# A change to a kernel

A Trainium2 kernel in Tile. Each change is traced through the code before it is run; then its result is given, and at the end why.

## The reference

~~~python
import jax, jax.numpy as jnp
from jax import lax
import numpy as np
D_MODEL = 1024
BATCH = 1
SEQ = 1024
DEPTH = 2
N_CONV_LAYERS = DEPTH // 2
N_MLA_LAYERS = DEPTH - N_CONV_LAYERS
CONV_WIDTH = 3
V_HEAD_DIM = 128
N_HEADS = D_MODEL // V_HEAD_DIM
QK_NOPE_DIM = 128
QK_ROPE_DIM = 64
KV_LORA_RANK = D_MODEL // 4
Q_LORA_RANK = 3 * D_MODEL // 8
D_FF = -(-8 * D_MODEL // (3 * 256)) * 256
ROPE_THETA = 10000.0
RMS_EPS = 1e-6
Q_BLOCK = 128
kernel_name = "yoco_shortconv_mla_hybrid"
def rms_norm(x, g):
    xf = x.astype(jnp.float32)
    y = xf * lax.rsqrt(jnp.mean(xf * xf, axis=-1, keepdims=True) + RMS_EPS)
    return (y * g.astype(jnp.float32)).astype(x.dtype)
def rope_tables(positions):
    inv_freq = ROPE_THETA ** (-jnp.arange(0, QK_ROPE_DIM, 2, dtype=jnp.float32) / QK_ROPE_DIM)
    ang = positions.astype(jnp.float32)[..., None] * inv_freq
    return jnp.cos(ang), jnp.sin(ang)
def apply_rope(x, cos, sin):
    cos = cos.astype(x.dtype)
    sin = sin.astype(x.dtype)
    x1, x2 = jnp.split(x, 2, axis=-1)
    return jnp.concatenate([x1 * cos - x2 * sin, x1 * sin + x2 * cos], axis=-1)
def short_conv_mixer(h, w_in, conv_w, w_out):
    s = h.shape[1]
    u = h @ w_in
    gate_b, gate_c, val = jnp.split(u, 3, axis=-1)
    z = gate_c * val
    zp = jnp.pad(z, ((0, 0), (CONV_WIDTH - 1, 0), (0, 0)))
    conv = sum(conv_w[k] * zp[:, k:k + s] for k in range(CONV_WIDTH))
    return (gate_b * conv) @ w_out
def swiglu_ffn(h, w13, w2):
    g, u = jnp.split(h @ w13, 2, axis=-1)
    return (jax.nn.silu(g) * u) @ w2
def shared_mla_kv(h, kv_norm_g, w_dkv, kv_latent_norm_g, w_ukv, cos, sin):
    b, s, _ = h.shape
    hn = rms_norm(h, kv_norm_g)
    ckv = hn @ w_dkv
    c_lat = rms_norm(ckv[..., :KV_LORA_RANK], kv_latent_norm_g)
    k_pe = apply_rope(ckv[..., KV_LORA_RANK:], cos, sin)
    kv = (c_lat @ w_ukv).reshape(b, s, N_HEADS, QK_NOPE_DIM + V_HEAD_DIM)
    k_nope, v = kv[..., :QK_NOPE_DIM], kv[..., QK_NOPE_DIM:]
    return k_nope, k_pe, v
def causal_block_attention(q_nope, q_pe, k_nope, k_pe, v):
    b, s = q_nope.shape[:2]
    nb = s // Q_BLOCK
    qn = q_nope.reshape(b, nb, Q_BLOCK, N_HEADS, QK_NOPE_DIM).transpose(1, 0, 2, 3, 4)
    qr = q_pe.reshape(b, nb, Q_BLOCK, N_HEADS, QK_ROPE_DIM).transpose(1, 0, 2, 3, 4)
    starts = jnp.arange(nb, dtype=jnp.int32) * Q_BLOCK
    k_idx = jnp.arange(s, dtype=jnp.int32)
    scale = (QK_NOPE_DIM + QK_ROPE_DIM) ** -0.5
    neg = jnp.finfo(jnp.float32).min
    def one_block(args):
        qn_b, qr_b, start = args
        sc = (jnp.einsum('bqhd,bkhd->bhqk', qn_b, k_nope)
              + jnp.einsum('bqhr,bkr->bhqk', qr_b, k_pe))
        sc = sc.astype(jnp.float32) * scale
        q_idx = start + jnp.arange(Q_BLOCK, dtype=jnp.int32)
        mask = k_idx[None, :] <= q_idx[:, None]
        p = jax.nn.softmax(jnp.where(mask, sc, neg), axis=-1).astype(v.dtype)
        return jnp.einsum('bhqk,bkhd->bqhd', p, v)
    out = lax.map(one_block, (qn, qr, starts))
    return out.transpose(1, 0, 2, 3, 4).reshape(b, s, N_HEADS, V_HEAD_DIM)
def mla_mixer(h, w_dq, q_norm_g, w_uq, w_o, k_nope, k_pe, v, cos_h, sin_h):
    b, s, _ = h.shape
    cq = rms_norm(h @ w_dq, q_norm_g)
    q = (cq @ w_uq).reshape(b, s, N_HEADS, QK_NOPE_DIM + QK_ROPE_DIM)
    q_nope = q[..., :QK_NOPE_DIM]
    q_pe = apply_rope(q[..., QK_NOPE_DIM:], cos_h, sin_h)
    attn = causal_block_attention(q_nope, q_pe, k_nope, k_pe, v)
    return attn.reshape(b, s, N_HEADS * V_HEAD_DIM) @ w_o
def setup_inputs(seed: int = 0) -> dict:
    key = jax.random.key(seed)
    ks = iter(jax.random.split(key, 32))
    f32 = jnp.float32
    res_scale = (2 * DEPTH) ** -0.5
    def w(shape, fan_in, extra=1.0):
        return jax.random.normal(next(ks), shape, f32) * (fan_in ** -0.5) * extra
    def gain(shape):
        return 1.0 + 0.02 * jax.random.normal(next(ks), shape, f32)
    na, nm = N_CONV_LAYERS, N_MLA_LAYERS
    x = jax.random.normal(next(ks), (BATCH, SEQ, D_MODEL), f32)
    positions = jnp.broadcast_to(jnp.arange(SEQ, dtype=jnp.int32), (BATCH, SEQ))
    return {
        "x": x,
        "positions": positions,
        "conv_norm_g": gain((na, D_MODEL)),
        "conv_w_in": w((na, D_MODEL, 3 * D_MODEL), D_MODEL),
        "conv_w": w((na, CONV_WIDTH, D_MODEL), CONV_WIDTH),
        "conv_w_out": w((na, D_MODEL, D_MODEL), D_MODEL, res_scale),
        "conv_ffn_norm_g": gain((na, D_MODEL)),
        "conv_ffn_w13": w((na, D_MODEL, 2 * D_FF), D_MODEL),
        "conv_ffn_w2": w((na, D_FF, D_MODEL), D_FF, res_scale),
        "kv_norm_g": gain((D_MODEL,)),
        "w_dkv": w((D_MODEL, KV_LORA_RANK + QK_ROPE_DIM), D_MODEL),
        "kv_latent_norm_g": gain((KV_LORA_RANK,)),
        "w_ukv": w((KV_LORA_RANK, N_HEADS * (QK_NOPE_DIM + V_HEAD_DIM)), KV_LORA_RANK),
        "mla_norm_g": gain((nm, D_MODEL)),
        "mla_w_dq": w((nm, D_MODEL, Q_LORA_RANK), D_MODEL),
        "mla_q_norm_g": gain((nm, Q_LORA_RANK)),
        "mla_w_uq": w((nm, Q_LORA_RANK, N_HEADS * (QK_NOPE_DIM + QK_ROPE_DIM)), Q_LORA_RANK),
        "mla_w_o": w((nm, N_HEADS * V_HEAD_DIM, D_MODEL), N_HEADS * V_HEAD_DIM, res_scale),
        "mla_ffn_norm_g": gain((nm, D_MODEL)),
        "mla_ffn_w13": w((nm, D_MODEL, 2 * D_FF), D_MODEL),
        "mla_ffn_w2": w((nm, D_FF, D_MODEL), D_FF, res_scale),
        "final_norm_g": gain((D_MODEL,)),
    }
def reference(x, positions,
              conv_norm_g, conv_w_in, conv_w, conv_w_out,
              conv_ffn_norm_g, conv_ffn_w13, conv_ffn_w2,
              kv_norm_g, w_dkv, kv_latent_norm_g, w_ukv,
              mla_norm_g, mla_w_dq, mla_q_norm_g, mla_w_uq, mla_w_o,
              mla_ffn_norm_g, mla_ffn_w13, mla_ffn_w2,
              final_norm_g):
    cos, sin = rope_tables(positions)
    cos_h, sin_h = cos[:, :, None, :], sin[:, :, None, :]
    h = x
    k_nope = k_pe = v = None
    for i in range(DEPTH):
        if i < N_CONV_LAYERS:
            h = h + short_conv_mixer(rms_norm(h, conv_norm_g[i]), conv_w_in[i], conv_w[i], conv_w_out[i])
            h = h + swiglu_ffn(rms_norm(h, conv_ffn_norm_g[i]), conv_ffn_w13[i], conv_ffn_w2[i])
        else:
            if i == N_CONV_LAYERS:
                k_nope, k_pe, v = shared_mla_kv(h, kv_norm_g, w_dkv, kv_latent_norm_g, w_ukv, cos, sin)
            j = i - N_CONV_LAYERS
            h = h + mla_mixer(rms_norm(h, mla_norm_g[j]), mla_w_dq[j], mla_q_norm_g[j], mla_w_uq[j],
                              mla_w_o[j], k_nope, k_pe, v, cos_h, sin_h)
            h = h + swiglu_ffn(rms_norm(h, mla_ffn_norm_g[j]), mla_ffn_w13[j], mla_ffn_w2[j])
    return rms_norm(h, final_norm_g)
_drawn_inputs = setup_inputs
def setup_inputs(seed=0):
    import zlib
    import numpy as np
    out = dict(_drawn_inputs(seed))
    spreads = {}
    factors = {'conv_norm_g': 3.21,
     'conv_ffn_norm_g': 6.997,
     'kv_norm_g': 8.0,
     'kv_latent_norm_g': 8.0,
     'mla_norm_g': 8.0,
     'mla_q_norm_g': 8.0,
     'mla_ffn_norm_g': 23.564,
     'final_norm_g': 8.724}
    for name, (base, spread) in spreads.items():
        noise = np.random.default_rng([zlib.crc32(name.encode()), seed]).standard_normal(out[name].shape)
        drawn = base * np.exp(spread * noise) if base else spread * noise
        out[name] = __import__('jax').numpy.asarray(drawn.astype(out[name].dtype))
    for name, factor in factors.items():
        out[name] = (out[name] * factor).astype(out[name].dtype)
    return out
~~~

## The kernel

This version passes the check below. Parts that the changes do not touch are left out, as marked.

~~~python
from contextlib import ExitStack
import numpy as np
import concourse.bass as bass
import concourse.tile as tile
from concourse import mybir
from concourse._compat import with_exitstack
F32 = mybir.dt.float32
F32R = mybir.dt.float32r
I32 = mybir.dt.int32
AF = mybir.ActivationFunctionType
ALU = mybir.AluOpType
AX = mybir.AxisListType
P = 128
S = 1024
D = 1024
KD = D // P
DFF = 2816
KF = DFF // P
# ... lines 19 to 41 left out
def trunk(ctx, tc, aps, out):
    nc = tc.nc
    A = aps
    const = ctx.enter_context(tc.tile_pool(name="const", bufs=1))
    slots = ctx.enter_context(tc.tile_pool(name="slots", bufs=1))
    phase = {}
    def enter(name):
# ... lines 49 to 51 left out
        phase["pool"] = phase["stack"].enter_context(tc.tile_pool(name=name, bufs=1))
    def enter_psum(two, one):
# ... lines 54 to 56 left out
        phase["psum"] = phase["pstack"].enter_context(tc.tile_pool(name="ps", bufs=1, space=bass.MemoryType.PSUM))
        phase["ps"] = (two, one)
    small = ctx.enter_context(tc.tile_pool(name="small", bufs=2))
    dram = ctx.enter_context(tc.tile_pool(name="dram", bufs=1, space=bass.MemoryType.DRAM))
    NSLOT = 30
    def slot(name, dt=F32, shape=None):
        return slots.tile(shape or [P, S], dt, name=name, tag="act", bufs=NSLOT)
    tmp = lambda name, shape=None, dt=F32: slot(name, dt, shape)
    def raw_tile(name):
        return slots.tile([P, S], F32, name=name, tag="raw", bufs=5)
    def hi_tile(name):
        return slots.tile([P, S], F32R, name=name, tag="whi", bufs=4)
    def lo_tile(name):
        return slots.tile([P, S], F32R, name=name, tag="wlo", bufs=4)
    def pslot(name, tag, bufs, dt=F32, shape=None):
        return phase["pool"].tile(shape or [P, S], dt, name=name, tag=tag, bufs=bufs)
# ... lines 73 to 76 left out
    def ps2(name):
        return phase["psum"].tile([P, S], F32, name=name, tag="ps2", bufs=phase["ps"][0])
    def ps1(name):
        return phase["psum"].tile([P, 512], F32, name=name, tag="ps1", bufs=phase["ps"][1])
    def move(dst, src):
        nc.gpsimd.dma_start(dst, src)
    def split(hi, lo, src, gain=None, eng=None):
        if gain is None:
            nc.scalar.copy(out=hi, in_=src)
# ... lines 86 to 106 left out
    def gemm(ps, wh, wl, xh, xl, kc, first=True, last=True):
        ps = halves_of(ps)
        hs = [slice(0, 512), slice(512, S)]
        for i, k in enumerate(kc):
            st, en = first and i == 0, last and i == len(kc) - 1
            for q in range(2):
                nc.tensor.matmul(ps[q], lhsT=wh(k), rhs=xh(k)[:, hs[q]], start=st, stop=False)
# ... lines 114 to 117 left out
    def three(ps, wh, wl, xh, xl, st, en):
        nc.tensor.matmul(ps, lhsT=wh, rhs=xh, start=st, stop=False)
# ... lines 120 to 122 left out
    ones = const.tile([P, P], F32, name="ones")
    nc.vector.memset(ones, 1.0)
# ... lines 125 to 129 left out
    nc.scalar.dma_start(ident, A["ident"])
    col, r0 = {}, 0
    for nm in ("conv_norm_g", "conv_w", "conv_ffn_norm_g", "kv_norm_g", "mla_norm_g", "kv_latent_norm_g",
               "mla_q_norm_g", "mla_ffn_norm_g", "final_norm_g"):
        a = A[nm]
# ... lines 135 to 140 left out
        col[nm] = r0
        r0 += n
    cmask = const.tile([P, P], F32, name="cmask")
    nc.gpsimd.dma_start(cmask, A["cmask"])
    def gcol(nm, k):
        return vec[:, col[nm] + k:col[nm] + k + 1]
# ... lines 147 to 153 left out
    def rsqrt(sums, nt, dim):
        var = small.tile([P, KD], F32, name="var")[:, :nt]
        nc.vector.tensor_scalar(var, sums, 1.0 / dim, EPS, ALU.mult, ALU.add)
        r = small.tile([P, KD], F32, name="r")[:, :nt]
        nc.scalar.activation(r, var, AF.Sqrt)
        nc.vector.reciprocal(r, r)
        e = small.tile([P, KD], F32, name="e")[:, :nt]
# ... lines 161 to 163 left out
        rs = small.tile([P, KD], F32, name="rs", bufs=3)[:, :nt]
        nc.vector.tensor_tensor(rs, r, e, ALU.mult)
        return rs
    def token_sums(blocks):
        sp = ps1("sp")
        for tb, parts in enumerate(blocks):
            for i, a in enumerate(parts):
                nc.tensor.matmul(sp[:, tb:tb + 1], lhsT=a, rhs=ones[:, 0:1], start=i == 0, stop=i == len(parts) - 1)
# ... lines 172 to 178 left out
    def bcast(dg, n):
        out = []
        for q in range(n):
            rp = ps1("rp")
            nc.tensor.matmul(rp, lhsT=ones, rhs=dg[:, q * 512:(q + 1) * 512], start=True, stop=True)
            out.append(rp)
        return out
    def diag(new, sums, nt, dim=D):
        dg = new("dg")[:, :nt * P]
        diagonals(dg, rsqrt(sums, nt, dim), nt)
# ... lines 189 to 193 left out
    st = Stream()
    hd = dram.tile([KD, P, S], F32, name="hd")
    md = {"conv": dram.tile([KD, P, S], F32, name="md_conv")}
    for nm in ("f1", "f2"):
        md[nm] = dram.tile([7, KF // 2, P, 512], F32, name="md_" + nm)
        md[nm + "w"] = dram.tile([4, (KF // 2 + 1) // 2, P, S], F32, name="mw_" + nm)
    class Steps:
        def __init__(self):
            self.pe, self.pre, self.post = [], {}, {}
        def add(self, fn):
            self.pe.append(fn)
            return len(self.pe) - 1
        def before(self, n, *fns):
            self.pre.setdefault(max(n, 0), []).extend(fns)
        def after(self, n, *fns):
            self.post.setdefault(n, []).extend(fns)
        def run(self):
            end = max([len(self.pe)] + [n + 1 for n in (*self.pre, *self.post)])
            with tc.manual_schedule():
                for n in range(end):
                    for fn in self.pre.get(n, ()):
                        fn()
                    if n < len(self.pe):
                        self.pe[n]()
                    for fn in self.post.get(n, ()):
                        fn()
    class Operand:
        def __init__(self, gname):
            self.gname, self.raw, self.X, self.late = gname, {}, {}, []
        def block(self, f, t, kk, R):
            b = slot("xraw")
            for c in range(2):
                k = f * 4 + 2 * kk + c
                nc.vector.scalar_tensor_tensor(b[:, c * 512:(c + 1) * 512], st.h[k][:, t * 512:(t + 1) * 512],
# ... lines 228 to 230 left out
        def flush(self):
            while self.late:
                self.late.pop(0)()
        def part(self, name, kk, b):
            hi, lo = slot("xh", F32R), slot("xl", F32R)
            nc.scalar.copy(out=hi, in_=b)
# ... lines 237 to 272 left out
    class Quad:
# ... lines 274 to 311 left out
        def evict(self, name):
            b = self.bank.pop(name)
            add = lambda o, a: nc.vector.tensor_tensor(o, b, a, ALU.add)
            if name == 1:
                self.C1 = work("c1")
                nc.scalar.copy(out=self.C1[:, 512:], in_=b)
# ... lines 318 to 336 left out
        def add(self, steps, op, name):
# ... lines 338 to 340 left out
            if name == 3:
                for j, fn in enumerate(self.done):
                    steps.after(n + 1 + j, lambda fn=fn: fn(self.C1, self.C2))
            return n
    FILL = 7
    def up(steps, quads, op):
        head, n0 = quads[:FILL], len(steps.pe)
        a, b = quads[:2]
        n = {}
        for x, i in [(a, 1), (b, 1), (a, 2), (b, 2), *((x, i) for x in head[2:] for i in (1, 2)),
                     *((x, i) for i in (5, 6, 7, 4, 3) for x in (a, b)),
                     *((x, i) for x in quads[2:] for i in ((5, 6, 7, 4, 3) if x in head else (1, 2, 5, 6, 7, 4, 3)))]:
            n[x, i] = x.add(steps, op, i)
        for x in head:
            steps.before(n[x, 1] - 9, x.load_a)
            steps.before(n[x, 1] - 2, x.pair)
        for x in quads:
            n5 = n[x, 5]
            if x in head:
                steps.before(n5 - 9, x.load_a, x.load_b)
            else:
                steps.before(n5 - 11, x.load_a)
                steps.before(n5 - 10, x.load_b)
                steps.before(n5 - 5, x.pair)
            e = 0 if x.eng is nc.vector else 1
            steps.before(n5 - 3 - e, x.sum3, x.sum1)
            steps.before(n5 - 2, lambda x=x: x.half(5))
            steps.before(n[x, 6] - 2, x.sum2, lambda x=x: x.half(6))
            steps.before(n[x, 7] - 2, lambda x=x: x.half(7))
            steps.before(n[x, 4] - 2, lambda x=x: x.half(4))
            steps.before(n[x, 3] - 2, x.sum4, lambda x=x: x.half(3))
        return n0
    def load_h(order):
        for n in order:
            st.h[n] = slot("h")
            nc.sync.dma_start(st.h[n], hd[n])
    def complete(n, t, final, keep=True):
        final(n, t)
        if t and keep:
            nc.sync.dma_start(hd[n], st.h[n])
    class Plain:
        def __init__(self, steps, wv, groups, x, final):
            self.ends = []
            for t in range(2):
                for cb in range(2):
                    self.product(steps, wv, groups, x, final, t, cb)
        def product(self, steps, wv, groups, x, final, t, cb):
            banks = []
            for g, ks in enumerate(groups):
# ... lines 390 to 397 left out
                for c in range(len(ks)):
                    def run(box=box, g=g, c=c, ks=ks):
                        if g == 0 and c == 0:
                            banks.extend(ps1("pl") for _ in range(4))
                        wh, wl = box["w"]
                        xh, xl = x.get(t, g, c)
                        for q in range(4):
                            ws = slice(c * 512 + q * P, c * 512 + (q + 1) * P)
                            three(banks[q], wh[:, ws], wl[:, ws], xh, xl, g == 0 and c == 0,
                                  g == len(groups) - 1 and c == len(ks) - 1)
                    s = steps.add(run)
# ... lines 409 to 414 left out
            def evict(q):
                n = cb * 4 + q
                hv = st.h[n][:, t * 512:(t + 1) * 512]
# ... lines 418 to 421 left out
    class Streamed:
        def __init__(self, m, groups, start):
            self.m, self.groups, self.start, self.p = m, groups, start, {}
        def prepare(self, steps, s, t, g):
            box, ks = {}, self.groups[g]
# ... lines 427 to 433 left out
            steps.before(max(s - 8, self.start + 2) if g == len(self.groups) - 1 else s - 8, load)
# ... lines 435 to 437 left out
    class Kept:
        def __init__(self, O, groups):
            self.O, self.groups = O, groups
        def prepare(self, *a):
            pass
        def get(self, t, g, c):
            return [x[:, t * 512:(t + 1) * 512] for x in self.O[self.groups[g][c] - self.groups[0][0]]]
# ... lines 445 to 454 left out
    class Down:
        def __init__(self, steps, m, ws, nk, w, final, keep=True):
            self.m, self.ws, self.half, self.final, self.keep = m, ws, nk // 2, final, keep
            self.groups = [list(range(a, min(a + 2, self.half))) for a in range(0, self.half, 2)]
# ... lines 459 to 462 left out
        def product(self, steps, i):
            wb, mb, outs = SEVEN[i]
            banks = []
            for g, ks in enumerate(self.groups):
# ... lines 467 to 486 left out
                for c, k in enumerate(ks):
                    def run(box=box, c=c, g=g, k=k):
                        if k == 0:
                            banks.extend(ps1("dn") for _ in range(4))
                        (mh, ml), (wh, wl) = box["mp"], box["wp"]
                        cs = slice(c * 512, (c + 1) * 512)
                        for q in range(4):
                            ws = slice(c * 512 + q * P, c * 512 + (q + 1) * P)
                            three(banks[q], wh[:, ws], wl[:, ws], mh[:, cs], ml[:, cs], k == 0, k == self.half - 1)
                    s = steps.add(run)
                    if c == 0:
# ... lines 498 to 500 left out
                        steps.before(max(s - 8, self.start + 2) if g == len(self.groups) - 1 else s - 8, load_m)
# ... lines 502 to 505 left out
            def evict(q, cb, t, sign):
                hv = st.h[cb * 4 + q][:, t * 512:(t + 1) * 512]
# ... lines 508 to 510 left out
            for j, o in enumerate(todo):
                steps.after(s + (j // 2 if i < 6 else 0), lambda o=o: evict(*o))
    class Norm:
        def __init__(self):
            self.sq = [[], []]
        def add(self, n, t):
            sq = work("nsq")[:, :512]
            nc.scalar.activation(sq, st.h[n][:, t * 512:(t + 1) * 512], AF.Square)
            a = self.sq[t]
            a.append(sq)
            if len(a) > 2 and not (t and n > 4):
                nc.vector.tensor_tensor(a[0], a[0], a.pop(1), ALU.add)
        def sums(self, t):
            return token_sums(blocks_of(*self.sq[t]))
    class Boundary:
        def __init__(self, gname):
            self.op, self.norm = Operand(gname), Norm()
        def first(self, steps, n, at):
            def R():
                self.R0 = work("R0")[:, :512]
                nc.scalar.copy(out=self.R0, in_=bcast(self.d, 1)[0])
            steps.before(n, lambda: setattr(self, "d", diag(half_tile, self.norm.sums(0), 4)))
# ... lines 533 to 536 left out
        def second(self, steps, n):
            steps.before(n + 2, lambda: setattr(self, "d", diag(half_tile, self.norm.sums(1), 4)))
            steps.before(n + 4, lambda: setattr(self, "R1", bcast(self.d, 1)[0]))
            todo = self.op.second(lambda f, kk: self.op.block(f, 1, kk, self.R1))
            for m, fn in zip((4, 5, 6, 7, 7, 8, 9, 10, 11, 12, 13, 14, 15, 16), todo):
                steps.before(n + m, fn)
    x2 = A["x"].rearrange("a b c -> (a b) c")
    w_in = A["conv_w_in"].rearrange("a k n -> (a k) n").rearrange("(k p) n -> p k n", p=P)
# ... lines 545 to 555 left out
    def gate_pair(j):
        def done(i, c):
            y = kept[i]
            nc.vector.tensor_tensor(y, y, c, ALU.mult)
            nc.sync.dma_start(md["conv"][i], y)
        return Quad(w_in, j * P, (j + 1) * P, AF.Copy, [lambda c1, c2: done(j, c1), lambda c1, c2: done(j + 1, c2)], nc.gpsimd)
    conv_quads = [f(*a) for j in range(0, KD, 2) for f, a in ((conv_pair, (j,)), (conv_pair, (j + 1,)), (gate_pair, (j,)))]
    steps = Steps()
    xt = [None] * KD
    xop = Operand("conv_norm_g")
    xs, xsum = {}, small.tile([P, KD], F32, name="xsum")
# ... lines 567 to 569 left out
    def start():
# ... lines 571 to 575 left out
        st.h = [slot("h") for _ in range(KD)]
# ... lines 577 to 604 left out
    def first_x():
        for k, pt in enumerate(turned(0)):
            nc.vector.tensor_copy(st.h[k][:, :512], pt)
# ... lines 608 to 614 left out
                b = slot("xraw")
                for c in range(2):
                    k = f * 4 + 2 * kk + c
                    o, g = b[:, c * 512:(c + 1) * 512], gcol("conv_norm_g", k)
                    if c:
                        nc.scalar.activation(o, pts[k], AF.Copy, scale=g)
                    else:
                        nc.vector.tensor_scalar(o, pts[k], g, None, ALU.mult)
                xop.raw.setdefault((f, 0), {})[kk] = b
                xop.flush()
                xop.part((f, 0), kk, b)
        xop.flush()
    def raw_x(ks):
        for k in ks:
            nc.scalar.copy(out=st.h[k][:, 512:], in_=chunk(1, k))
            nc.sync.dma_start(hd[k], st.h[k])
    def second_block(f, kk):
        b = slot("xraw")
        for c in range(2):
            k = f * 4 + 2 * kk + c
            nc.scalar.activation(b[:, c * 512:(c + 1) * 512], chunk(1, k), AF.Copy, scale=gcol("conv_norm_g", k))
        xop.raw.setdefault((f, 1), {})[kk] = b
    steps.before(0, start, first_x)
    up(steps, conv_quads, xop)
    steps.before(0, first_parts)
    steps.before(1, lambda: squares(1))
    steps.before(2, lambda: raw_x((0, 1, 2, 3)))
    steps.before(3, lambda: raw_x((4, 5, 6, 7)))
    steps.before(4, lambda: scaled(1))
    for m, fn in zip((5, 6, 6, 7, 7, 8, 9, 10, 11, 12, 13, 14, 15, 16), xop.second(second_block)):
        steps.before(m, fn)
    def ffn_quads(w13, m):
        wv = w13.rearrange("a k n -> (a k) n").rearrange("(k p) n -> p k n", p=P)
        first = {}
        def store(i, j, t):
            nc.sync.dma_start(m[i - 1, j], t)
        def one(j):
            last, j0, box = j >= KF // 2, j % (KF // 2), {}
            def product(c1, c2):
                nc.vector.tensor_tensor(c1, c1, c2, ALU.mult)
                store(2 if last else 1, j0, c1[:, :512])
                if last:
                    store(3, j0, c1[:, 512:])
                    box["b"] = [(c[:, :512], c[:, 512:]) for c in (first.pop(j0), c1)]
                else:
                    first[j] = c1
            def left(c1, c2):
                (b11, b12), (b21, b22) = box["b"]
                box["s"] = work("msum")
                box["t1"], box["t2"] = box["s"][:, :512], box["s"][:, 512:]
                sub(5, box["t1"], b12, b11)
            def right(c1, c2):
                (b11, b12), (b21, b22) = box["b"]
                sub(6, box["t2"], b22, box["t1"])
            def low(c1, c2):
                (b11, b12), (b21, b22) = box["b"]
                sub(7, b12, b22, b12)
            def corner(c1, c2):
                (b11, b12), (b21, b22) = box["b"]
                sub(4, b21, box["t2"], b21)
            def sub(i, o, x, y):
                nc.vector.tensor_tensor(o, x, y, ALU.subtract)
                store(i, j0, o)
            done = [product, left, right, low, corner] if last else [product]
            return Quad(wv, j * P, DFF + j * P, AF.Silu, done, nc.vector)
        return [one(j + f) for j in range(KF // 2) for f in (0, KF // 2)]
    def weight_sums(w, out):
        wv, half = w.rearrange("(k p) n -> p k n", p=P), KF // 2
        groups = [list(range(k, min(k + 2, half))) for k in range(0, half, 2)]
        def one(i, src, add, g):
            o = [out[j, g][:, :len(groups[g]) * 512].rearrange("p (k m) -> p k m", m=512) for j in range(4)]
            if isinstance(src, tuple):
                (a, b), k = src, groups[g][0]
                k += b * half
                src = wv[:, k:k + len(groups[g]), (1 - a) * 512:(2 - a) * 512]
            else:
                src = o[src]
            if add:
                nc.gpsimd.dma_start(o[i], src, accum_op=ALU.add)
            else:
# ... lines 695 to 706 stand in the diff
    pl = Plain(steps, kp(flat(A["conv_w_out"])), pairs(0, KD), Streamed(md["conv"], pairs(0, KD), n0), bd.norm.add)
    e = pl.ends
# ... lines 709 to 716 stand in the diff
        two_pi = 2.0 * np.pi
        magic = 1.5 * 2.0 ** 23
        m = _parts(two_pi * 1024.0, 4, 11)
        p = _parts(two_pi, 4, 11)
        lim = 3.1415925
        def load():
            a, b = slot("rot"), slot("rot")
            box.update(ang=a[:, :512], k1=a[:, 512:], k2=b[:, :512], x=b[:, 512:])
            if hh == 0:
                nc.sync.dma_start(invf, A["invf"])
            nc.sync.dma_start(box["x"].bitcast(I32), A["positions"][:, ts].broadcast_to([P, 512]))
        def begin():
            nc.vector.tensor_copy(box["ang"], box["x"].bitcast(I32))
            nc.vector.tensor_scalar(box["ang"], box["ang"], invf, None, ALU.mult)
        def rnd(k, f):
            nc.vector.tensor_scalar(box[k], box["ang"], f, magic, ALU.mult, ALU.add)
            nc.vector.tensor_scalar(box[k], box[k], -magic, None, ALU.add)
        def sub(k, part):
            nc.vector.scalar_tensor_tensor(box["ang"], box[k], -part, box["ang"], ALU.mult, ALU.add)
        def sin():
            a, k, x = box["ang"], box["k1"], box["x"]
            nc.vector.tensor_scalar(a, a, lim, -lim, ALU.min, ALU.max)
            nc.vector.tensor_scalar(k, a, -1.0, None, ALU.mult)
            nc.vector.tensor_tensor(k, k, a, ALU.max)
            nc.vector.tensor_scalar(k, k, -1.0, float(np.pi / 2), ALU.mult, ALU.add)
            nc.scalar.activation(x, a, AF.Sin)
            nc.scalar.activation(a, k, AF.Sin)
            nc.vector.tensor_scalar(x[64:128], x[64:128], -1.0, None, ALU.mult)
            nc.sync.dma_start(rd[0, :, ts], a)
            nc.sync.dma_start(rd[1, :, ts], x)
        out = [load, begin, lambda: rnd("k1", 1.0 / (two_pi * 1024.0))]
        subs = [("k1", m[0]), ("k1", m[1]), "k2", ("k2", p[0]), ("k2", p[1]), ("k1", m[2]), ("k2", p[2]),
                ("k1", m[3]), ("k2", p[3]), "k2", *(("k2", q) for q in p)]
        out += [(lambda: rnd("k2", 1.0 / two_pi)) if x == "k2" else (lambda x=x: sub(*x)) for x in subs]
        return out + [sin]
    invf = const.tile([P, 1], F32, name="invf")
    st.xh, st.xl = [None] * KD, [None] * KD
    rsq = {"acc": None, "late": []}
    def raw_parts(n, t=None):
        ts = slice(0, S) if t is None else slice(t * 512, (t + 1) * 512)
        if st.xh[n] is None:
            st.xh[n], st.xl[n] = slot("xh", F32R), slot("xl", F32R)
        if rsq["acc"] is None:
            rsq["acc"], rsq["seen"] = work("acc"), set()
        split(st.xh[n][:, ts], st.xl[n][:, ts], st.h[n][:, ts])
        new = [q for q in range(2) if (t is None or q == t) and q not in rsq["seen"]]
        if new:
            assert len(new) == 1 and t is not None
            nc.scalar.activation(rsq["acc"][:, ts], st.h[n][:, ts], AF.Square)
            rsq["seen"].update(new)
            return
        sq = work("sqh")
        nc.scalar.activation(sq[:, :ts.stop - ts.start], st.h[n][:, ts], AF.Square)
        if n >= 4 and t == 1:
            rsq["late"].append(sq)
        else:
            nc.vector.tensor_tensor(rsq["acc"][:, ts], rsq["acc"][:, ts], sq[:, :ts.stop - ts.start], ALU.add)
    def parts_done(n, t):
        if n >= 4 and t:
            raw_parts(n, t)
    dn = Down(steps, md["f1"], md["f1w"], KF, flat(A["conv_ffn_w2"]), parts_done)
    e = dn.ends
    for j, fn in enumerate(tables(0) + tables(1)):
        steps.before(dn.start + 6 + j, fn)
    for j in range(4):
        steps.before(e[3] + 3 + 2 * j, lambda n=j: raw_parts(n, 0))
        steps.before(e[4] + 3 + 2 * j, lambda n=j + 4: raw_parts(n, 0))
        steps.before(e[5] + 3 + 2 * j, lambda n=j: raw_parts(n, 1))
    w_dkv = A["w_dkv"].rearrange("(k p) n -> p k n", p=P)
    w_dq = A["mla_w_dq"].rearrange("a (k p) n -> p (a k) n", p=P)
    class Latent:
        def __init__(self, wsrc, gname, eng, dup=False):
            self.wsrc, self.gname, self.eng, self.dup = wsrc, gname, eng, dup
        def load(self):
            self.raw = raw_tile("wlat")
            self.m = ROPE if self.dup else P
            nc.sync.dma_start(self.raw[:, :KD * self.m].rearrange("p (k m) -> p k m", m=self.m), self.wsrc)
        def gain(self):
            g = vec[:, col[self.gname]:col[self.gname] + KD].unsqueeze(2)
            v = self.raw[:, :KD * self.m].rearrange("p (k m) -> p k m", m=self.m)
# ... lines 797 to 807 left out
        def run(self, kk):
            if kk == 0:
                self.ps = [ps1("ps_l"), ps1("ps_l")]
            for k in (2 * kk, 2 * kk + 1):
                ws = slice(k * P, (k + 1) * P)
                for q in range(2):
                    ts = slice(q * 512, (q + 1) * 512)
                    three(self.ps[q], self.hi[:, ws], self.lo[:, ws], st.xh[k][:, ts], st.xl[k][:, ts], k == 0, k == KD - 1)
# ... lines 816 to 823 left out
    n0 = len(steps.pe)
    for kk in (0, 2):
        for x in kvs:
            for d in range(2):
                steps.add(lambda x=x, k=kk + d: x.run(k))
    for x in (*qs, kr_):
        for k in range(4):
            steps.add(lambda x=x, k=k: x.run(k))
    for x, s_ in zip((*kvs, *qs, kr_), (0, 2, 8, 12, 16, 20)):
        x.prepare(steps, n0 + s_)
# ... lines 834 to 840 left out
    def r_bcast():
        lat["R"] = work("R")
        for q, rp in enumerate(bcast(lat["d"], 2)):
            nc.scalar.copy(out=lat["R"][:, q * 512:(q + 1) * 512], in_=rp)
# ... lines 845 to 855 left out
    def lat_part(x, gname, i, new):
        for q, rp in enumerate(lat["R2"]):
# ... lines 858 to 861 left out
    def cq_tile(i):
        return slots.tile([P, S], F32R, name="cq", tag="raw", bufs=5)
    lp = lambda j: slot("lat_part", F32R)
    steps.before(n0 + 3, r_sums)
    steps.before(n0 + 5, r_bcast)
    for x, s_ in zip((*kvs, *qs), (7, 7, 11, 15, 19)):
        steps.after(n0 + s_, lambda x=x: lat_evict(x))
    steps.before(n0 + 10, lambda: lat_sums(kvs, KVL))
    steps.before(n0 + 12, lat_bcast)
    for i, x in enumerate(kvs):
        steps.before(n0 + 12 + i, lambda i=i, x=x: lat_part(x, "kv_latent_norm_g", i, lp))
    steps.before(n0 + 21, lambda: lat_sums(qs, QL))
    steps.before(n0 + 23, lat_bcast)
    for i, x in enumerate(qs):
        steps.before(n0 + 23, lambda i=i, x=x: lat_part(x, "mla_q_norm_g", i, cq_tile if i == 0 else lp))
# ... lines 877 to 882 left out
    steps.after(n0 + 23, kr_evict)
    steps.run()
# ... lines 885 to 888 left out
    for i, nm in enumerate(("cos", "sin")):
        rot[nm] = pslot(nm, nm, 1)
        nc.sync.dma_start(rot[nm], rd[i])
# ... lines 892 to 908 left out
    w_ukv = A["w_ukv"].rearrange("(k p) (h c) -> p k h c", p=P, c=2 * P)
    w_uq = A["mla_w_uq"].rearrange("a (k p) (h c) -> p (a k) h c", p=P, c=P + ROPE)
# ... lines 911 to 942 left out
    def make_qr(h):
# ... lines 944 to 954 left out
        for a in range(2):
            t = slot("qrs", F32R)
            for i, y in enumerate((yh, yl)):
# ... lines 958 to 961 left out
    def scores(K, Q, qb):
# ... lines 963 to 966 left out
        for i, (q, k) in enumerate(terms):
# ... lines 968 to 971 left out
        mx = small.tile([P, 1], F32, name="mx", bufs=4)
# ... lines 973 to 975 left out
        rsum = small.tile([P, 1], F32, name="rsum", bufs=4)
# ... lines 977 to 999 left out
                split(h_[:, 1, P:], l_[:, 1, P:], tv[:, 1, P:])
            else:
                split(h_, l_, tv)
        for kb in range(nb):
            h_, l_ = PT[kb // 2]
            vs = slice(kb * P, (kb + 1) * P)
            cs = slice(P, 256) if kb == nb - 1 else slice(0, 256)
            f, e = kb == 0, kb == nb - 1
            nc.tensor.matmul(o[:, cs], lhsT=V[0][:, vs], rhs=h_[:, kb % 2, cs], start=f, stop=False)
            nc.tensor.matmul(o[:, cs], lhsT=V[0][:, vs], rhs=l_[:, kb % 2, cs], start=False, stop=False)
            nc.tensor.matmul(o[:, cs], lhsT=V[1][:, vs], rhs=h_[:, kb % 2, cs], start=False, stop=e)
        if h in Od:
            split(Od[h][0][:, i * 256:(i + 1) * 256], Od[h][1][:, i * 256:(i + 1) * 256], o[:, :256])
            return
        oh, ol = (pslot("oh", "oh", 1, F32R, [P, 256]), pslot("ol", "ol", 1, F32R, [P, 256]))
        split(oh, ol, o[:, :256])
        move(od[h, 0, :, i * 256:(i + 1) * 256], oh)
        move(od[h, 1, :, i * 256:(i + 1) * 256], ol)
    make_k(0)
    make_k(1)
    make_qr(0)
    make_q(0)
    make_v(0)
    make_q(1)
    w_o = A["mla_w_o"].rearrange("a (k p) n -> p (a k) n", p=P)
    def load_o(k, hi, lo):
        move(hi, od[k, 0])
        move(lo, od[k, 1])
        return hi, lo
    def project_o(O, k0, ns, t=None, final=None):
        nk = len(O)
        hi, lo = wsplit("wo", w_o[:, k0:k0 + nk, ns[0] * P:(ns[-1] + 1) * P], [P, nk, len(ns) * P])
        for i, n in enumerate(ns):
            c = slice(i * P, (i + 1) * P)
            if t is None:
                st.h[n] = slot("h")
                nc.sync.dma_start(st.h[n], hd[n])
                ps = ps2("ps_wo")
                gemm(ps, lambda k: hi[:, k, c], lambda k: lo[:, k, c], lambda k: O[k][0], lambda k: O[k][1], range(nk))
                nc.vector.tensor_tensor(st.h[n], ps, st.h[n], ALU.add)
                continue
            ts = slice(t * 512, (t + 1) * 512)
            ps = ps1("ps_wo")
            for k in range(nk):
                three(ps, hi[:, k, c], lo[:, k, c], O[k][0][:, ts], O[k][1][:, ts], k == 0, k == nk - 1)
            nc.vector.tensor_tensor(st.h[n][:, ts], ps, st.h[n][:, ts], ALU.add)
            final(n, t)
    enter_psum(*ATT_PS)
    Od = {}
    pend = []
    for h in range(H):
        if h >= 6:
            Od[h] = (tmp("oth", dt=F32R), tmp("otl", dt=F32R))
        if h + 1 < H:
            jobs = [lambda h=h: make_k(h + 1), lambda h=h: make_q(h + 1)]
            if h % 2:
                jobs = [lambda: make_qr(h + 1), lambda: make_v(h + 1)] + jobs
        else:
            r_ = lambda: slot("oth", F32R)
            O0 = [load_o(k, r_(), r_() if k < 3 else cq_tile(4 - k)) for k in range(5)]
            O1 = [load_o(5, r_(), r_())] + [Od[6], Od[7]]
            jobs = [lambda n=n: project_o(O0, 0, (n,)) for n in range(KD)]
        if h == 0:
            jobs = []
        per = {0: ((),) * 4, 2: ((), (0,), (1,), ()), 4: ((0,), (1,), (2,), (3,)), 8: ((0, 1), (2, 3), (4, 5), (6, 7))}[len(jobs)]
        for i in range(4):
            pa = scores(Kt[h], Qt[h], 2 * i)
            pb = scores(Kt[h], Qt[h], 2 * i + 1)
            if len(pend) == DEPTH:
                pv(*pend.pop(0))
            pend.append((Vt[h], i, pa, pb, h))
            for j in per[i]:
                jobs[j]()
    for u in pend:
        pv(*u)
    enter("ffn")
    enter_psum(0, 8)
    steps = Steps()
    bd = Boundary("mla_ffn_norm_g")
    pl = Plain(steps, kp(flat(A["mla_w_o"])), pairs(5, H), Kept(O1, pairs(5, H)), bd.norm.add)
# ... lines 1080 to 1086 stand in the diff
        hv = st.h[n][:, t * 512:(t + 1) * 512]
        if t and n >= 4:
            nc.vector.tensor_scalar(hv, hv, gcol("final_norm_g", n), None, ALU.mult)
        else:
            nc.scalar.activation(hv, hv, AF.Copy, scale=gcol("final_norm_g", n))
    rows, turns = {}, {}
    def out_rows(t):
        rows[t] = rsqrt(fnorm.sums(t), 4, D)
    def out_turn(tb, q):
        pt = turns[tb, q] = ps1("fps")
        for k in range(4):
            nc.tensor.transpose(pt[:, k * P:(k + 1) * P], st.h[4 * q + k][:, tb * P:(tb + 1) * P], ident)
    def out_store(tb, q):
        o, r = work("o")[:, :512], rows[tb // 4][:, tb % 4:tb % 4 + 1]
        pt = turns.pop((tb, q))
        if (tb + q) % 2 == 0:
            nc.scalar.activation(o, pt, AF.Copy, scale=r)
        else:
            nc.vector.tensor_scalar(o, pt, r, None, ALU.mult)
        nc.sync.dma_start(out[tb * P:(tb + 1) * P, q * 512:(q + 1) * 512], o)
    dn = Down(steps, md["f2"], md["f2w"], KF, flat(A["mla_ffn_w2"]), finish, keep=False)
    e = dn.ends
    steps.before(e[4] + 5, lambda: out_rows(0))
    for tb in range(4):
        for q in range(2):
            steps.before(e[4] + 6 + 2 * tb + q, lambda tb=tb, q=q: (out_turn(tb, q), out_store(tb, q)))
    for tb in range(4, KD):
        steps.before(e[6] - 6 + tb - 4, lambda tb=tb: out_turn(tb, 0))
    late = [lambda tb=tb: out_turn(tb, 1) for tb in range(4, KD)]
    stores = [lambda tb=tb, q=q: out_store(tb, q) for q in range(2) for tb in range(4, KD)]
    steps.after(e[6], lambda: out_rows(1), *late, *stores)
    steps.run()
    phase["stack"].close()
    phase["pstack"].close()
_INS = ["x", "positions", "conv_norm_g", "conv_w_in", "conv_w", "conv_w_out", "conv_ffn_norm_g", "conv_ffn_w13",
        "conv_ffn_w2", "kv_norm_g", "w_dkv", "kv_latent_norm_g", "w_ukv", "mla_norm_g", "mla_w_dq", "mla_q_norm_g",
        "mla_w_uq", "mla_w_o", "mla_ffn_norm_g", "mla_ffn_w13", "mla_ffn_w2", "final_norm_g"]
def _constants():
    i = np.arange(P)
    return {
        "ident": np.eye(P, dtype=np.float32),
        "cmask": np.where(i[None, :] <= i[:, None], FMAX, -FMAX).astype(np.float32),
        "invf": np.tile((10000.0 ** (-np.arange(0, ROPE, 2) / ROPE)).astype(np.float32), 4).reshape(P, 1),
    }
def kernel(**inputs):
    import concourse.bacc as bacc
    from concourse.bass_utils import run_bass_kernel_spmd
    nc = bacc.Bacc("TRN2", target_bir_lowering=False, num_devices=1, dynamic_dma_scratch_size=8192)
    arrays, aps = {}, {}
    for name, a in [(n, inputs[n]) for n in _INS] + list(_constants().items()):
        a = np.ascontiguousarray(a)
        arrays[f"in_{name}_dram"] = a
        aps[name] = nc.dram_tensor(f"in_{name}_dram", a.shape, mybir.dt.from_np(a.dtype), kind="ExternalInput").ap()
    out = nc.dram_tensor("out_0_dram", (1, S, D), F32, kind="ExternalOutput").ap()
    with tile.TileContext(nc, **TC) as tc:
        trunk(tc, aps, out.rearrange("a b c -> (a b) c"))
    r = run_bass_kernel_spmd(nc, [arrays], core_ids=[0])
    return r.results[0]["out_0_dram"]
~~~

## The check

Each version is built for the chip and then run in the instruction-level simulator with its race detector on. The run must end, and the outputs must be finite and agree with the reference within bounds. A version can fail by a data race, a semaphore race, a deadlock, NaN or inf, wrong values, a read of memory that it has not written, or a refusal by the build. The simulator fills memory that was never written with NaN and refuses most reads of bytes that still belong to an earlier tile. Tile gives a tile its slot at its first write; tiles of one tag take their slots in the order in which the code first writes them, while other ready work may be reordered; a deadlock over slots is found when the kernel is built.

## Change 1, to the kernel above

~~~diff
--- before.py
+++ after.py
@@ -695,12 +695,20 @@
                 nc.gpsimd.dma_start(o[i], src)
         stages = ((0, (1, 0), False), (3, (0, 0), False), (0, (1, 1), True), (3, (1, 0), True),
                   (1, 0, False), (1, (0, 0), True), (2, 1, False), (2, (0, 1), True))
-        return [[lambda st=st, g=g: one(*st, g) for g in range(len(groups))] for st in stages]
+        return [lambda st=st, g=g: one(*st, g) for st in stages for g in range(len(groups))]
+    def paced(steps, n, fn):
+        def run():
+            a, b = [small.tile([P, 1], F32, name=nm, bufs=16) for nm in ("pace", "paced")]
+            nc.scalar.copy(out=a, in_=ones[:, 0:1])
+            nc.gpsimd.tensor_copy(b, a)
+            fn()
+        steps.before(n, run)
     flat = lambda w: w.rearrange("a k n -> (a k) n")
     kp = lambda w: w.rearrange("(k p) n -> p k n", p=P)
     pairs = lambda a, b: [list(range(k, min(k + 2, b))) for k in range(a, b, 2)]
-    for j, fn in enumerate(x for stage in weight_sums(flat(A["conv_ffn_w2"]), md["f1w"]) for x in stage):
-        steps.before(4 + 2 * j, fn)
+    sums = [x for w, out in (("conv_ffn_w2", "f1w"), ("mla_ffn_w2", "f2w")) for x in weight_sums(flat(A[w]), md[out])]
+    for n in range(16, 100, 4):
+        paced(steps, n, sums.pop(0))
     bd = Boundary("conv_ffn_norm_g")
     n0 = len(steps.pe)
     steps.before(n0, lambda: load_h(range(KD)))
@@ -709,8 +717,8 @@
     bd.first(steps, e[1] + 5, (e[1] + 7, e[1] + 9, e[1] + 11, e[1] + 13))
     bd.second(steps, e[3] + 1)
     n0 = up(steps, ffn_quads(A["conv_ffn_w13"], md["f1"]), bd.op)
-    for j, fn in enumerate(x for stage in weight_sums(flat(A["mla_ffn_w2"]), md["f2w"]) for x in stage):
-        steps.before(n0 + 6 + 3 * j, fn)
+    for n in range(n0 + 14, n0 + 154, 4):
+        paced(steps, n, sums.pop(0))
     rd = dram.tile([2, P, S], F32, name="rd")
     def tables(hh):
         ts, box = slice(hh * 512, (hh + 1) * 512), {}
@@ -1080,7 +1088,9 @@
     e = pl.ends
     bd.first(steps, e[1] + 4, (e[1] + 5, e[1] + 6, e[1] + 6, e[1] + 7))
     bd.second(steps, e[3] + 1)
-    up(steps, ffn_quads(A["mla_ffn_w13"], md["f2"]), bd.op)
+    n0 = up(steps, ffn_quads(A["mla_ffn_w13"], md["f2"]), bd.op)
+    for j, fn in enumerate(sums):
+        paced(steps, n0 + 2 + 7 * j // 2, fn)
     fnorm = Norm()
     def finish(n, t):
         fnorm.add(n, t)
~~~

### Trace

1. The diff, hunk by hunk.
 - `weight_sums` now returns one flat list (stage outer, group inner) instead of a list of eight lists.
 - `paced` is new. At step `n` it takes two `[P, 1]` F32 tiles from `small` (names `pace` and `paced`, `bufs=16`), copies `ones[:, 0:1]` on ScalarE, copies that on GpSimd, then calls `fn`.
 - The `f1w` loop at `4 + 2 * j` is replaced by a joint list `sums` over `f1w` then `f2w`, popped at steps 16, 20, ..., 96.
 - The `f2w` loop at `n0 + 6 + 3 * j` is replaced by pops at `n0 + 14`, ..., `n0 + 150`.
 - In the second `Steps`, `n0` is taken from `up`, and the rest of `sums` goes to `n0 + 2 + 7 * j // 2`.

2. List length. `half = KF // 2 = 11`, so `groups` is `[0,1] ... [8,9], [10]`, six groups. Eight stages give 48 closures per weight, 96 in all. Indices 0 to 47 write `md["f1w"]`, and 48 to 95 write `md["f2w"]`. The lambda binds `st=st, g=g`, and `one` closes over the `wv`, `groups` and `out` of its own `weight_sums` call, so a late call still reaches its own weight. The default `st` shadows the Stream only inside that lambda, as before.

3. Pops. `range(16, 100, 4)` has 21 values, taking indices 0 to 20. `range(n0 + 14, n0 + 154, 4)` has 35, taking 21 to 55. 40 remain, 56 to 95, all for `f2w`. `sums.pop(0)` is evaluated while registering, so the final `enumerate(sums)` sees exactly those 40. None is lost or issued twice.

4. Is every block of `f1w` written before Down reads it? `conv_quads` has 12 quads of 7 steps, 84. Plain adds 2 × 2 × 8 = 32, so the FFN `n0` is 116. The 22 FFN quads give 154 steps, so `dn.start` is 270 if nothing unseen adds steps. Index 47 is the 27th pop of the second loop: 116 + 14 + 4 × 26 = 234. The first pop there is 130 and the last 266, which is index 55 and belongs to `f2w`. The weight load is among the left-out lines; the visible mate load sits at `s - 8`, hence 262 at the earliest. A weight load would have to run 36 steps ahead of the first product to overtake step 234. The margin closes this on what is printed.

5. The same question for `f2w` in the second schedule. `pairs(5, H)` is `[5,6], [7]`, three steps, times four products: 12. So `n0 = 12` and `dn.start = 166`. `n0 + 2 + 7 * j // 2` parses as `(7 * j) // 2`: j=0 gives 14, j=1 gives 17, j=20 gives 84, j=39 gives 14 + 136 = 150. The last call is stage `(2, (0, 1), True)` with group 5, whose block is used only in the group 5 step of a product, 176 or later. Group 0 of that stage is j=34, step 133. A load eight steps early falls at 158 and reads only finished blocks. The exact weight-load step is not printed, but the lead would have to exceed 16 steps even for the latest block.

6. Order among the DMAs on one block. Stage `(0, (1, 0), False)` writes `o[0]`, stage `(0, (1, 1), True)` accumulates into it, and stage `(1, 0, False)` copies it to `o[1]`. The list keeps stage order, and registered steps are strictly increasing over it, so program order holds across both schedules. The split at index 56 falls after `f2w` stage 0 (indices 48 to 53) and groups 0 and 1 of stage `(3, (0, 0))`; indices 56 to 59 are its remaining groups, and every accumulate comes after. The DMA page of the Trainium skill warns that an accumulate beside another access of the same bytes loses data and that a queue gives no completion order. Here `o` is a slice of a `dram` pool tile that lives through the kernel, so Tile records the RAW and WAW pairs and emits the waits, across attention too.

7. New instructions. `nc.scalar.copy(out=a, in_=ones[:, 0:1])` reads `ones`, filled whole by `nc.vector.memset(ones, 1.0)`. `nc.gpsimd.tensor_copy(b, a)` reads `a` just after its write, SBUF to SBUF, with no PSUM operand, in 128 partitions. The GpSimd neighbours are the quad sums and the DMA issue. The page on that engine warns that consecutive Pool instructions do not order different Q7 cores, but `b` is read by nobody, and each core touches its own 16 partitions of `a`. No stale read arises.

8. Could the sixteen slots close a cycle? Trip 17 of `pace` writes the slot that the GpSimd copy of trip 1 read, so ScalarE waits on Pool work sixteen calls back. Pool waits on the ScalarE copy of its own call, and its DMA waits on earlier DMAs of the same block. All these run inside `tc.manual_schedule()` in written order and every wait points backwards, so no cycle forms. `b` is never read and is released after its write. The tile is requested and written in the same call, so slot order equals write order.

9. Does `fn` get ordered after the pace copy? Only by Pool's queue; no data edge exists from `b` to the DMA. If the DMA ran early, only timing would change, since its operands are the weights and `o`.

10. Names. `flat` and `A` exist before `sums`. `md["f1w"]` and `md["f2w"]` are made by `md[nm + "w"]`. The comprehension's `out`, `w` and `x` stay in its own scope, so `out_store` still sees the kernel output. `for n in range(...)` rebinds `n` in trunk, but the visible closures take `n` as a parameter or default. Rebinding `n0` after the first `steps.run()` harms nothing visible: `Streamed` received its start as a value. Method `Norm.sums` and the parameter `sums` of `rsqrt` are separate from the list. Left-out lines could use these names; nothing printed does.

11. Space. 32 tiny slots come to 128 bytes of data per partition, and 1 KiB if each is padded to 32 bytes. Visible `slots` use is (30 + 5 + 4 + 4) × 4096 = 176128 bytes, with the phase pools partly left out, so a total cannot be formed. Growth is small, yet this is the one refusal the page cannot exclude.

12. Weighing. The riskiest new access is the second schedule's `f2w` accumulate close before Down's weight loads; `n0 + 2 + 7 * j // 2`, ending at 150 against a start of 166, closes it, together with Tile's tracking of the DRAM tile. What remains is an SBUF total near its limit. The forecast is a pass.

Verdict before the run: it passes the check (chance of passing: 86 in 100).

### Result

The version passed the check. It also gave the right result on a Trainium2 chip.

## Why change 1 passed

A near version produced NaN or inf:

~~~text
NonfiniteError: mw_f1_93 has 131072 nan elements, 100%
~~~

From that version to this one:

~~~diff
--- before.py
+++ after.py
@@ -696,10 +696,18 @@
         stages = ((0, (1, 0), False), (3, (0, 0), False), (0, (1, 1), True), (3, (1, 0), True),
                   (1, 0, False), (1, (0, 0), True), (2, 1, False), (2, (0, 1), True))
-        return [[lambda st=st, g=g: one(*st, g) for g in range(len(groups))] for st in stages]
+        return [lambda st=st, g=g: one(*st, g) for st in stages for g in range(len(groups))]
+    def paced(steps, n, fn):
+        def run():
+            a, b = [small.tile([P, 1], F32, name=nm, bufs=16) for nm in ("pace", "paced")]
+            nc.scalar.copy(out=a, in_=ones[:, 0:1])
+            nc.gpsimd.tensor_copy(b, a)
+            fn()
+        steps.before(n, run)
     flat = lambda w: w.rearrange("a k n -> (a k) n")
     kp = lambda w: w.rearrange("(k p) n -> p k n", p=P)
     pairs = lambda a, b: [list(range(k, min(k + 2, b))) for k in range(a, b, 2)]
-    for j, fn in enumerate(x for stage in weight_sums(flat(A["conv_ffn_w2"]), md["f1w"]) for x in stage):
-        pass
+    sums = [x for w, out in (("conv_ffn_w2", "f1w"), ("mla_ffn_w2", "f2w")) for x in weight_sums(flat(A[w]), md[out])]
+    for n in range(16, 100, 4):
+        paced(steps, n, sums.pop(0))
     bd = Boundary("conv_ffn_norm_g")
     n0 = len(steps.pe)
@@ -710,6 +718,6 @@
     bd.second(steps, e[3] + 1)
     n0 = up(steps, ffn_quads(A["conv_ffn_w13"], md["f1"]), bd.op)
-    for j, fn in enumerate(x for stage in weight_sums(flat(A["mla_ffn_w2"]), md["f2w"]) for x in stage):
-        pass
+    for n in range(n0 + 14, n0 + 154, 4):
+        paced(steps, n, sums.pop(0))
     rd = dram.tile([2, P, S], F32, name="rd")
     def tables(hh):
@@ -1081,5 +1089,7 @@
     bd.first(steps, e[1] + 4, (e[1] + 5, e[1] + 6, e[1] + 6, e[1] + 7))
     bd.second(steps, e[3] + 1)
-    up(steps, ffn_quads(A["mla_ffn_w13"], md["f2"]), bd.op)
+    n0 = up(steps, ffn_quads(A["mla_ffn_w13"], md["f2"]), bd.op)
+    for j, fn in enumerate(sums):
+        paced(steps, n0 + 2 + 7 * j // 2, fn)
     fnorm = Norm()
     def finish(n, t):
~~~

The change could most easily have broken by leaving a block of `md["f1w"]` or `md["f2w"]` unfilled, or filled after `Down` reads it. Two weights of 8 × 6 = 48 calls give 96. The loops `range(16, 100, 4)` and `range(n0 + 14, n0 + 154, 4)` pop 21 and 35, and `for j, fn in enumerate(sums)` takes the other 40. The last `f1w` call is at step 234, before a `Down` that starts at 270; the last `f2w` call is at 150, before 166. `for st in stages for g in range(len(groups))` keeps each write ahead of its accumulate.

In the near version both loop bodies are `pass`, so no printed line runs a weight sum. Its message names `mw_f1_93` with 131072 NaN elements, 100%. That is 128 × 1024, one whole `[P, S]` block of the tile named `"mw_" + nm`, still holding the simulator's fill. The `paced(steps, n, sums.pop(0))` lines supply those writes. The corresponding failure of `md["f2w"]` was not run separately. The deciding rule, that every block is written before its first read, follows from the code, and the message shows the fill.

The trace in hindsight. Steps 3, 4 and 5 decided it: 21 + 35 + 40 = 96 calls, with last writes at 234 against 270 and at 150 against 166. Those numbers recount correctly. Step 12's "an SBUF total near its limit" is a guess, since step 11 had formed no total; the successful build settles that doubt. Steps 4 and 5 rested on a left-out weight load, bounded only by margins of 36 and 16 steps. Step 10 left open whether unseen lines use the rebound names. The pass settles both for the simulator, and the right result on the chip agrees.

To carry over. When calls that fill a DRAM scratch are spread over several schedules by popping one list, count calls against pops, then compare the last write's step for each buffer with its first reader's step.
